# A change to a kernel

A Trainium2 kernel in Tile. Each change is traced through the code before it is run; then its result is given, and at the end why.

## The inputs

From the reference program:

~~~python
D_MODEL = 1024
BATCH = 1
SEQ = 1024
DEPTH = 2
GRID_W = 64
CHUNK = 128
Q_BLOCK = 128
D_A = D_MODEL // 2
H_A = 8
HD_A = D_A // H_A
D_B = D_MODEL // 2
HEAD_DIM = 64
H_B = D_B // HEAD_DIM
KV_HEADS = 2
Q_PER_KV = H_B // KV_HEADS
D_KV = KV_HEADS * HEAD_DIM
ROPE_AXIS_DIM = HEAD_DIM // 2
ROPE_THETA = 10000.0
EPS = 1e-6
SPLITS = (D_A, D_A, D_A, D_B, D_KV, D_KV, D_B)
D_IN = sum(SPLITS)
D_MIX = D_A + D_B
DEPTH_2 = 1
N_MIXERS = 4
NORM_EPS = 1e-6
GLA_HEADS = 4
GLA_DK = D_MODEL // 2
GLA_DV = D_MODEL
GLA_RANK = 16
GLA_TAU = 16.0
GLA_CHUNK = 64
GLA_IN = 2 * GLA_DK + 2 * GLA_DV + GLA_RANK
RWKV_HEAD = 64
RWKV_HEADS = D_MODEL // RWKV_HEAD
RWKV_DECAY_RANK = 64
RWKV_A_RANK = 64
RWKV_GATE_RANK = 128
RWKV_GN_EPS = 64e-5
RWKV_SHIFT_MIXES = 6
SB_HEADS = 16
SB_HEAD_DIM = D_MODEL // SB_HEADS
SB_BLOCK = 128
ML_HEADS = 4
ML_DK = D_MODEL // 2
ML_DV = D_MODEL
ML_CHUNK = 64
ML_IN = 2 * ML_DK + 2 * ML_DV + 2 * ML_HEADS
FFN_DIM = 2816
CONV_WIDTH = 3
def setup_inputs(seed=0):
    out = dict(first_inputs(seed))
    for name, value in second_inputs(seed + 1).items():
        if name != "x":
            out[name + "_2"] = value
    return out
def setup_inputs(seed=0):
    import zlib
    import numpy as np
    out = dict(_drawn_inputs(seed))
    spreads = {}
    factors = {'ln_a_b': 2.915,
     'q_norm_g': 8.0,
     'k_norm_g': 8.0,
     'l0_norm1_2': 3.939,
     'l0_gla_b_alpha_2': 3.648,
     'l0_gla_out_norm_2': 8.0,
     'l0_norm2_2': 6.1,
     'l0_ffn_conv_b_2': 6.28,
     'final_norm_2': 2.891}
    for name, (base, spread) in spreads.items():
        noise = np.random.default_rng([zlib.crc32(name.encode()), seed]).standard_normal(out[name].shape)
        drawn = base * np.exp(spread * noise) if base else spread * noise
        out[name] = jnp.asarray(drawn.astype(out[name].dtype))
    for name, factor in factors.items():
        out[name] = (out[name] * factor).astype(out[name].dtype)
    return out
~~~

## The kernel

This version passes the check below. Parts that the changes do not touch are left out, as marked.

~~~python
from contextlib import ExitStack
import numpy as np
import concourse.bass as bass
import concourse.tile as tile
from concourse import mybir
F32 = mybir.dt.float32
F32R = mybir.dt.float32r
U32 = mybir.dt.uint32
AF = mybir.ActivationFunctionType
ALU = mybir.AluOpType
AX = mybir.AxisListType
PSUM = bass.MemoryType.PSUM
DRAM = bass.MemoryType.DRAM
EPS = 1e-6
NT = 8
KT = 8
FT = 22
N_WARM = 20
def build(tc, a):
    nc = tc.nc
    seq = [0]
    def T(pool, shape, tag, dt=F32, bufs=None):
        seq[0] += 1
        return pool.tile(shape, dt, tag=tag, name=f"{tag}_{seq[0]}", bufs=bufs)
    def opened(stack, name, side="left"):
        return stack.enter_context(tc.tile_pool(name=name, bufs=1, side=side, reuse_waits="tile"))
    def opened_psum(stack, name):
        return stack.enter_context(tc.tile_pool(name=name, bufs=1, space=PSUM, reuse_waits="tile"))
    def tt(out, in0, in1, op, eng=None):
        (eng or nc.vector).tensor_tensor(out=out, in0=in0, in1=in1, op=op)
    def stt(out, in0, scalar, in1, op0, op1):
        nc.vector.scalar_tensor_tensor(out=out, in0=in0, scalar=scalar, in1=in1, op0=op0, op1=op1)
    def mm(out, lhsT, rhs, start, stop):
        nc.tensor.matmul(out, lhsT, rhs, start=start, stop=stop)
    def act(out, in_, func, **kw):
        nc.scalar.activation(out=out, in_=in_, func=func, **kw)
    def load(out, in_):
        nc.sync.dma_start(out=out, in_=in_)
    def split(hi, lo, src, on_act=False):
        if on_act:
            nc.scalar.copy(hi, src)
        else:
            nc.vector.tensor_copy(hi, src)
        tt(lo, src, hi, ALU.subtract)
    top = ExitStack()
    top.enter_context(tc.manual_schedule(engines={mybir.EngineType.PE}))
    cst = opened(top, "cst")
    dram = top.enter_context(tc.tile_pool(name="dram", bufs=1, space=DRAM))
    ident = T(cst, [128, 128], "ident")
    load(ident, a["cst"][:, 0:128])
    identr = T(cst, [128, 128], "identr", F32R)
    nc.vector.tensor_copy(identr, ident)
    nhalf = T(cst, [128, 8], "nhalf")
    nc.vector.memset(nhalf, -0.5)
    def rstd_of(ss, n=1):
        v = T(cst, [128, n], f"ve{n}", bufs=4)
        nc.vector.tensor_scalar(out=v, in0=ss, scalar1=EPS, scalar2=None, op0=ALU.add)
        r = T(cst, [128, n], f"rs{n}", bufs=4)
        tt(r, v, nhalf[:, 0:n], ALU.pow, nc.gpsimd)
        return r
    def bcast(p, src, n, tag, bufs=1):
        t = T(p, [128, n], tag, bufs=bufs)
        load(t, src.broadcast_to([128, n]))
        return t
    xpool = opened(top, "xpool")
    def big(dt=F32R):
        return T(xpool, [128, 8192], "X", dt, bufs=2)
    def hT_half():
        return big().rearrange("p (s k t) -> p s k t", s=2, k=KT)
    class Weights:
        def __init__(self, names, p, p5, n5):
            self.p, self.p5, self.n5 = p, p5, n5
            self.chunks = [a[m][i] for m in names for i in range(a[m].shape[0])]
            self.done = []
            self.at = 0
        def get(self, n=1, ahead=4, on_act=False):
            i, self.at = self.at, self.at + n
            self.fill(ahead, on_act)
            return self.done[i:i + n]
        def fill(self, ahead, on_act=False):
            while len(self.done) < min(self.at + ahead, len(self.chunks)):
                i = len(self.done)
                raw = T(self.p, [128, 1024], "raw", bufs=2)
                load(raw, self.chunks[i])
                if i < self.n5 and (i - self.n5) % 8 > 2:
                    w = T(self.p5, [128, 2, 1024], "w5", F32R, bufs=5)
                else:
                    w = T(self.p, [128, 2, 1024], "w", F32R, bufs=3)
                split(w[:, 0], w[:, 1], raw, on_act)
                self.done.append(w)
    def to_T(src, dst, c0, ps_pool, n, k0=0):
        for j in range(0, n, 4):
            ps = T(ps_pool, [128, 4, 128], "tr", bufs=2)
            for k in range(4):
                nc.tensor.transpose(ps[:, k], src[:, (j + k) * 128:(j + k + 1) * 128], ident)
            split(dst[:, 0, k0 + j:k0 + j + 4, c0:c0 + 128],
                  dst[:, 1, k0 + j:k0 + j + 4, c0:c0 + 128], ps, on_act=True)
    def norm_scale(xt, xn, g):
        ss = T(cst, [128, 1], "ss", bufs=4)
        act(xn, xt, AF.Square, scale=1.0 / 32, accum_out=ss)
        r = rstd_of(ss)
        stt(xn, xt, r, g, ALU.mult, ALU.mult)
    def steps3(ps, L, R, ks, first, last):
        for k in ks:
            mm(ps, L(k, 0), R(k, 0), k == first, False)
            mm(ps, L(k, 0), R(k, 1), False, False)
            mm(ps, L(k, 1), R(k, 0), False, k == last)
    def mm3(ps, L, R, n):
        steps3(ps, L, R, range(n), 0, n - 1)
    def stat(hT, t):
        h, c = hT[t // 4], (t % 4) * 128
        return lambda k, s: h[:, s, k, c:c + 128]
    def wcols(ws, ncol):
        per = 1024 // ncol
        v = [w.rearrange("p s (k c) -> p s k c", c=ncol) for w in ws]
        return lambda k, s: v[k // per][:, s, k % per, :]
    def tok(src, t):
        return src[t * 128:(t + 1) * 128, :]
    class Norms:
        def __init__(self, src, g, tile, ps_pool, ahead=2):
            self.src, self.g, self.tile, self.ps, self.ahead = src, g, tile, ps_pool, ahead
            self.raw, self.ready, self.at, self.hT = [], [], 0, None
        def fetch(self):
            xt = self.tile("xt")
            load(xt, tok(self.src, len(self.raw)))
            self.raw.append(xt)
        def start(self):
            t = len(self.ready)
            if t < NT:
                if t == len(self.raw):
                    self.fetch()
                xn = self.tile("xn")
                norm_scale(self.raw[t], xn, self.g)
                self.ready.append(xn)
        def next(self):
            if self.at == NT:
                return
            if self.hT is None:
                self.hT = [hT_half(), hT_half()]
            while len(self.ready) < min(NT, self.at + self.ahead):
                self.start()
            t, self.at = self.at, self.at + 1
            to_T(self.ready[t], self.hT[t // 4], (t % 4) * 128, self.ps, KT)
            self.start()
    x_cur = a["x"]
    sW = ExitStack()
    pW = opened(top, "pW")
    W = Weights(["w_in0", "w_out0", "w_in1", "w_out1", "gla_w_in", "gla_w_out", "w_up", "w_down"],
                pW, opened(sW, "pW5"), 94)
    g_pre = T(cst, [128, 1024], "gpre")
    for l in range(2):
        sP = ExitStack()
        psL = opened_psum(sP, f"psA{l}")
        def tr(dt=F32):
            return T(psL, [128, 4, 128], "tr", dt, bufs=2)
        x_new = T(dram, [1024, 1024], f"x{l}")
        q_d = T(dram, [1024, 512], f"q{l}")
        y_d = T(dram, [1024, 512], f"y{l}")
        gb_d = T(dram, [512, 1024], f"gb{l}")
        sE = ExitStack()
        pE = opened(sE, f"pE{l}", "right")
        vn = [T(pE, [128, NT, 512], f"vn{s}", F32R) for s in range(2)]
        sN = ExitStack()
        pN = opened(sN, f"pN{l}", "right")
        norms = Norms(x_cur, g_pre, lambda tag: T(pN, [128, 1024], tag, bufs=2), psL)
        if l == 0:
            norms.fetch()
            load(g_pre, a["pre_g"][0:1, :].broadcast_to([128, 1024]))
            warm = tr()
            for _ in range(N_WARM):
                mm(warm[:, 0], ident, ident, True, True)
            norms.start()
            ws = W.get(4, 0, True)
            norms.start()
        else:
            ws = W.get(4)
        norms.next()
        hT = norms.hT
        lng = bcast(pE, a["ln_a_g"][l:l + 1, :], 512, "lng")
        lnb = bcast(pE, a["ln_a_b"][l:l + 1, :], 512, "lnb")
        sb = T(pE, [128, 8], "sb")
        load(sb, a["sb"][l])
        def token_block(ws, ncol, use, after=None, mid=None):
            for t in range(NT):
                ps = T(psL, [128, 512], "mm", bufs=6)[:, 0:ncol]
                for ks in (range(0, 4), range(4, KT)):
                    steps3(ps, stat(hT, t), wcols(ws, ncol), ks, 0, KT - 1)
                    if mid is not None and ks[0] == 0:
                        mid(t)
                use(t, ps)
                if after is not None:
                    after(t)
        def use_v(t, ps):
            st = T(pE, [128, 6], "bn", bufs=2)
            nc.vector.bn_stats(out=st, in_=ps)
            mv = T(pE, [128, 2], "mv", bufs=2)
            nc.vector.bn_aggr(out=mv, in_=st)
            r = rstd_of(mv[:, 1:2])
            v1 = T(pE, [128, 512], "t1", bufs=4)
            stt(v1, ps, mv[:, 0:1], lng, ALU.subtract, ALU.mult)
            stt(v1, v1, r, lnb, ALU.mult, ALU.add)
            split(vn[0][:, t], vn[1][:, t], v1, on_act=True)
        token_block(ws, 512, use_v, lambda t: norms.next(), lambda t: t == 0 and norms.next())
        sN.close()
        sY = ExitStack()
        pY = opened(sY, f"pY{l}", "right")
        yA = T(pY, [128, NT, 512], "yA")
        wsT = W.get()[0]
        def spatial(h):
            ps = T(psL, [128, 512], "mm", bufs=6)
            mm3(ps, lambda k, s: wsT[:, s, h * 128:h * 128 + 128],
                lambda k, s: vn[s][:, :, h * 64:h * 64 + 64], 1)
            act(yA[:, :, h * 64:h * 64 + 64], ps.rearrange("p (c d) -> p c d", d=64),
                AF.Identity, bias=sb[:, h:h + 1])
        late = []
        def use_g(t, ps):
            th = T(pE, [128, 512], "t1", bufs=4)
            act(th, ps, AF.Tanh, scale=0.5)
            stt(th, th, 1.0, ps, ALU.add, ALU.mult)
            late.append((t, th))
            if t >= 1:
                while late:
                    i, x = late.pop(0)
                    stt(yA[:, i], x, 0.5, yA[:, i], ALU.mult, ALU.mult)
        def after_g(t):
            if t == 0:
                for h in range(8):
                    spatial(h)
        token_block(W.get(4), 512, use_g, after_g)
        def use_u(t, ps):
            tt(yA[:, t], ps, yA[:, t], ALU.mult)
            load(tok(y_d, t), yA[:, t])
        token_block(W.get(4), 512, use_u)
        sY.close()
        sE.close()
        sR = ExitStack()
        pR = opened(sR, f"pR{l}", "right")
        Kst = T(pR, [128, 2, 2, 1024], "K", F32R)
        V = T(pR, [128, NT, 2, 192], "V", F32R)
        sT_ = ExitStack()
        pT = opened(sT_, f"pT{l}", "right")
        cs = T(pT, [128, 2, NT, 64], "cs")
        load(cs, a["rope"])
        tab = T(pT, [128, 2, 2, NT, 64], "tab")
        for i, (nm, sc) in enumerate((("q_norm_g", 0.125), ("k_norm_g", 1.0))):
            g = bcast(pT, a[nm][l:l + 1, :], 64, "g64")
            gsw = T(pT, [128, 64], "gsw")
            gv, sv = (x.rearrange("p (b u i) -> p b u i", u=2, i=16) for x in (g, gsw))
            for u in range(2):
                nc.vector.tensor_copy(sv[:, :, u], gv[:, :, 1 - u])
            for j, x in enumerate((g, gsw)):
                stt(tab[:, i, j], cs[:, j], sc, x.unsqueeze(1).broadcast_to([128, NT, 64]), ALU.mult, ALU.mult)
        def rope(dst, ps, n, i, t):
            sq = T(pT, [128, n * 64], f"sq{n}", bufs=2)
            act(sq, ps, AF.Square, scale=0.125)
            hv = lambda x: x.rearrange("p (h d) -> p h d", d=64)
            s = T(pT, [128, n], f"s{n}", bufs=2)
            nc.vector.tensor_reduce(out=s, in_=hv(sq), axis=AX.X, op=ALU.add)
            r = rstd_of(s, n)
            qn = T(pT, [128, n * 64], f"qn{n}", bufs=2)
            tt(hv(qn), hv(ps), r.unsqueeze(2).broadcast_to([128, n, 64]), ALU.mult)
            tt(hv(dst), hv(qn), tab[:, i, 0, t].unsqueeze(1).broadcast_to([128, n, 64]), ALU.mult)
            w4 = lambda x: x.rearrange("p (h b u i) -> p h b u i", b=2, u=2, i=16)
            st4 = tab[:, i, 1, t].rearrange("p (b u i) -> p b u i", u=2, i=16)
            for u in range(2):
                tt(w4(sq)[:, :, :, u, :], w4(qn)[:, :, :, 1 - u, :],
                   st4[:, :, u, :].unsqueeze(1).broadcast_to([128, n, 2, 16]), ALU.mult, nc.gpsimd)
            tt(dst, dst, sq, ALU.add)
        def use_q(t, ps):
            qr = T(pT, [128, 512], "t1", bufs=2)
            rope(qr, ps, 8, 0, t)
            load(tok(q_d, t), qr)
        token_block(W.get(4), 512, use_q)
        kds = {}
        def use_kv(t, ps):
            vv = ps[:, 128:256].rearrange("p (v d) -> p v d", d=64)
            nc.scalar.copy(V[:, t, :, 0:64], vv)
            tt(V[:, t, :, 64:128], vv, V[:, t, :, 0:64], ALU.subtract)
            nc.scalar.copy(V[:, t, :, 128:192], V[:, t, :, 0:64])
            kr = T(pT, [128, 128], "kr", bufs=2)
            rope(kr, ps[:, 0:128], 2, 1, t)
            kd = kds[t] = T(pT, [128, 2, 2, 2, 64], "kd", F32R, bufs=3)
            kb = kr.rearrange("p (v d) -> p v d", d=64).unsqueeze(2).broadcast_to([128, 2, 2, 64])
            nc.vector.tensor_copy(kd[:, 0], kb)
            tt(kd[:, 1], kb, kd[:, 0], ALU.subtract)
        def turn_k(t):
            kd = kds.pop(t)
            pk = tr(F32R)
            for s in range(2):
                for v in range(2):
                    nc.tensor.transpose(pk[:, s * 2 + v], kd[:, s, v].rearrange("p e d -> p (e d)"), identr)
            nc.scalar.copy(Kst[:, :, :, t * 128:t * 128 + 128], pk.rearrange("p (s v) t -> p s v t", s=2))
        token_block(W.get(2), 256, use_kv, lambda t: turn_k(t - 2) if t >= 2 else None)
        ws = W.get(4)
        for hf in range(2):
            for j in range(4):
                ps = T(psL, [128, 512], "mm", bufs=6)
                mm3(ps, wcols(ws[j:j + 1], 128), lambda k, s: hT[hf][:, s, k, :], KT)
                th = T(pT, [128, 512], "t1", bufs=2)
                act(th, ps, AF.Tanh, scale=0.5)
                stt(th, th, 1.0, ps, ALU.add, ALU.mult)
                load(gb_d[j * 128:(j + 1) * 128, hf * 512:hf * 512 + 512], th)
                if kds:
                    turn_k(min(kds))
        sT_.close()
        sP.close()
        sB = ExitStack()
        psL = opened_psum(sB, f"psB{l}")
        pB = opened(sB, f"pB{l}", "right")
        pQ = opened(sB, f"pQ{l}", "right")
        g_post = bcast(cst, a["post_g"][l:l + 1, :], 1024, "gpost")
        g_pre = bcast(cst, a["pre_g"][1:2, :] if l == 0 else a["norm1"], 1024, "gpre")
        XB = big(F32).rearrange("p (u k) -> p u k", u=8)
        XA = big().rearrange("p (u s k h t) -> p u s k h t", u=8, s=2, k=2, h=2)
        qf, ya = XB[:, 7, 0:512], XB[:, 7, 512:1024]
        count = [0, 0]
        qss, qTs, Ps, gbs, pos, yTs = {}, {}, {}, {}, {}, {}
        def prep_load(qt):
            load(qf, tok(q_d, qt))
            gbs[qt] = T(pB, [128, 4, 128], "gb", bufs=2)
            load(gbs[qt], gb_d[:, qt * 128:qt * 128 + 128].rearrange("(j p) t -> p j t", p=128))
            qs = qss[qt] = T(pQ, [128, 8, 2, 64], "qs", F32R)
            split(qs[:, :, 0], qs[:, :, 1], qf.rearrange("p (h d) -> p h d", d=64))
        def prep_turn(g):
            qt, kv = divmod(g, 2)
            qT = qTs[g] = T(pQ, [128, 4, 128], "qT", F32R, bufs=2)
            pq = tr(F32R)
            for k in range(4):
                nc.tensor.transpose(pq[:, k], qss[qt][:, 4 * kv + k].rearrange("p s d -> p (s d)"), identr)
            nc.scalar.copy(qT, pq)
        def scores(g):
            qt, kv = divmod(g, 2)
            sm = T(pQ, [128, 4], "sm", bufs=3)
            P = {}
            for hh in (0, 2, 1, 3):
                ps = T(psL, [128, 1024], "S", bufs=2)
                for c in range(2):
                    for s in range(2):
                        mm(ps[:, 512 * c:512 * c + 512], qTs[g][:, hh],
                           Kst[:, s, kv, 512 * c:512 * c + 512], s == 0, s == 1)
                    if c == 0:
                        yield
                nm = T(pQ, [128, 1], "nm", bufs=4)
                nc.vector.reduce_max(out=nm, in_=ps, axis=AX.X, negate=True)
                P[hh] = XB[:, count[1] % 7]
                count[1] += 1
                act(P[hh], ps, AF.Exp, bias=nm, accum_out=sm[:, hh:hh + 1])
                if hh == 3:
                    ri = T(pQ, [128, 4], "ri", bufs=3)
                    nc.vector.reciprocal(ri, sm)
                    rb = T(pQ, [128, 4, 64], "rb")
                    nc.vector.tensor_copy(rb, ri.unsqueeze(2).broadcast_to([128, 4, 64]))
                    Ps[g] = P, rb
                yield
        def turn(g, u):
            qt, kv = divmod(g, 2)
            P, rb = Ps[g]
            pr, k2 = divmod(u, 4)
            ptr = tr().rearrange("p (k e) t -> p k e t", k=2)
            for k in range(2):
                for e in range(2):
                    kt = 2 * k2 + k
                    nc.tensor.transpose(ptr[:, k, e], P[pr + 2 * e][:, kt * 128:kt * 128 + 128], ident)
            PT = XA[:, count[0] % 8]
            count[0] += 1
            split(PT[:, 0], PT[:, 1], ptr, on_act=True)
            return PT
        def gate(g):
            qt, kv = divmod(g, 2)
            rb = Ps[g][1]
            pr_ = tr()[:, 0:2]
            for j in range(2):
                nc.tensor.transpose(pr_[:, j], rb[:, 2 * j:2 * j + 2].rearrange("p h d -> p (h d)"), ident)
            gr = gbs[qt][:, 2 * kv:2 * kv + 2]
            stt(gr, gr, 0.5, pr_, ALU.mult, ALU.mult)
        def attend(g, u, PT):
            qt, kv = divmod(g, 2)
            pr, k2 = divmod(u, 4)
            if k2 == 0:
                pos[pr] = T(psL, [128, 512], "po", bufs=1)[:, 0:256]
            po = pos[pr]
            for k in range(2):
                kt = 2 * k2 + k
                for s in range(2):
                    mm(po, V[:, kt, kv, pr * 64:pr * 64 + 128], PT[:, s, k].rearrange("p h t -> p (h t)"),
                       kt == 0 and s == 0, kt == 7 and s == 1)
            if k2 == 3:
                mine, other = slice(64 * pr, 64 * pr + 64), slice(64 - 64 * pr, 128 - 64 * pr)
                ol = T(pB, [128, 256], "ol")
                nc.scalar.copy(ol[mine], po[other])
                tt(ol[mine], po[mine], ol[mine], ALU.add)
                gr = gbs[qt][mine, 2 * kv:2 * kv + 2]
                tt(gr, ol[mine].rearrange("p (j t) -> p j t", j=2), gr, ALU.mult)
                if kv == 1 and pr == 1:
                    yb = yTs[qt, 1] = T(pB, [128, 2, 4, 128], "yb", F32R)
                    split(yb[:, 0], yb[:, 1], gbs.pop(qt), on_act=True)
        def turn_ya(qt):
            load(ya, tok(y_d, qt))
            yTs[qt, 0] = T(pB, [128, 2, 4, 128], "ya", F32R)
            to_T(ya, yTs[qt, 0], 0, psL, 4)
        def project(qt):
            xt = T(pB, [128, 1024], "xt")
            load(xt, tok(x_cur, qt))
            tmp = T(pB, [128, 1024], "tmp")
            ss = T(cst, [128, 2], "ss2", bufs=2)
            for c in range(2):
                ps = T(psL, [128, 512], "o", bufs=1)
                for k in range(KT):
                    steps3(ps, lambda k, s: yTs[qt, k // 4][:, s, k % 4, :], wcols(wo[4 * c:4 * c + 4], 512),
                           [k], 0, KT - 1)
                    if k < KT - 1:
                        yield
                sl = slice(512 * c, 512 * c + 512)
                act(tmp[:, sl], ps, AF.Square, scale=1.0 / 32, accum_out=ss[:, c:c + 1])
                tt(tmp[:, sl], ps, g_post[:, sl], ALU.mult)
                if c == 1:
                    s = T(cst, [128, 1], "ss", bufs=4)
                    tt(s, ss[:, 0:1], ss[:, 1:2], ALU.add)
                    r = rstd_of(s)
                    stt(xt, tmp, r, xt, ALU.mult, ALU.add)
                    load(tok(x_new, qt), xt)
                yield
        wo = W.get(8)
        prep_load(0)
        prep_turn(0)
        prep_turn(1)
        for _ in scores(0):
            pass
        lag, proj, queue = [], None, []
        for g in range(2 * NT):
            qt, kv = divmod(g, 2)
            nxt = scores(g + 1) if g + 1 < 2 * NT else iter(())
            if kv == 0 and qt + 1 < NT:
                prep_load(qt + 1)
            for u in range(8):
                PT = turn(g, u)
                next(nxt, None)
                if u == 1:
                    gate(g)
                if u == 5 and g + 2 < 2 * NT:
                    prep_turn(g + 2)
                if kv == 0 and u == 2 and qt > 0:
                    queue.append(project(qt - 1))
                if queue and next(queue[0], 0) == 0:
                    queue.pop(0)
                    if queue:
                        next(queue[0])
                if kv == 1 and u == 7:
                    turn_ya(qt)
                lag.append((g, u, PT))
                if len(lag) > 2:
                    attend(*lag.pop(0))
        queue.append(project(NT - 1))
        while lag:
            attend(*lag.pop(0))
        for p in queue:
            for _ in p:
                pass
        sB.close()
        sR.close()
        x_cur = x_new
    x_new = T(dram, [1024, 1024], "xg")
    y_d = T(dram, [1024, 1024], "yg")
    sH = ExitStack()
    pY = opened(sH, "pY", "right")
    yTs = {0: [T(pY, [128, 2, 4, 128], f"yT{j}", F32R) for j in range(2)]}
    sG = ExitStack()
    pG = opened(sG, "pG", "right")
    pG4 = opened(sG, "pG4", "right")
    psG = opened_psum(sG, "psG")
    aT = T(pG, [33, 1024], "aT")
    nc.vector.memset(aT[32:33], 1.0)
    wup = T(pG, [33, 512], "wup")
    load(wup, a["w_alpha_up"])
    tri = T(pG, [128, 128], "tri")
    load(tri, a["cst"][:, 128:256])
    mask = T(pG, [128, 128], "mask")
    load(mask, a["cst"][:, 256:384])
    was = T(pG, [128, 1536], "kk", F32R)[:, 0:1024].rearrange("p (k c) -> p k c", k=8)
    def f4(dt=F32):
        return T(pG4, [128, NT, 128], "f4", dt, bufs=5)
    norms = Norms(x_cur, g_pre, lambda tag: f4().rearrange("p t i -> p (t i)"), psG)
    norms.start()
    norms.start()
    on = bcast(cst, a["gla_out_norm"], 1024, "gpost")
    def gmm(n=512):
        return T(psG, [128, 512], "mm", bufs=2)[:, 0:n]
    def split_alpha():
        wal = f4()
        load(wal, a["w_alpha_down"])
        nc.vector.tensor_copy(was, wal)
        tt(was[:, :, 16:32], wal[:, :, 16:32], was[:, :, 0:16], ALU.subtract)
    def alpha_low():
        for hf in range(2):
            ps = gmm()
            for k in range(KT):
                for s in range(2):
                    mm(ps, was[:, k], hT[hf][:, s, k, :], k == 0 and s == 0, k == KT - 1 and s == 1)
            nc.scalar.copy(aT[0:32, hf * 512:hf * 512 + 512], ps[0:32])
    def log_decay(h):
        z = T(psG, [128, NT, 128], "big")
        for t in range(NT):
            mm(z[:, t], aT[:, t * 128:t * 128 + 128], wup[:, h * 128:h * 128 + 128], True, True)
        la = f4()
        act(la, z, AF.Abs)
        act(la, la, AF.Exp, scale=-1.0)
        act(la, la, AF.Ln, bias=1.0)
        stt(la, z, 0.0, la, ALU.min, ALU.subtract)
        return la
    ch = lambda x: x.rearrange("p t (c i) -> p t c i", c=2)
    def decays(la):
        bT = T(psG, [128, NT, 128], "big")
        for i in range(NT):
            mm(bT[:, i], la[:, i], tri, True, True)
        eb, enb, ek = f4(), f4(), f4()
        act(enb, bT, AF.Exp, scale=-1.0)
        bl = T(pG, [128, NT, 2, 1], "bl")
        nc.vector.tensor_copy(bl, ch(bT)[:, :, :, 63:64])
        tt(ch(ek), bl.broadcast_to([128, NT, 2, 64]), ch(bT), ALU.subtract)
        act(ek, ek, AF.Exp)
        act(eb, bT, AF.Exp)
        eA = T(pG, [128, NT, 1], "eA")
        eB = T(pG, [128, NT, 1], "eB")
        eAB = T(pG, [128, NT, 1], "eAB")
        nc.vector.tensor_copy(eA, eb[:, :, 63:64])
        nc.vector.tensor_copy(eB, eb[:, :, 127:128])
        tt(eAB, eA, eB, ALU.mult)
        return eb, enb, ek, eA, eB, eAB
    def chunks(h, v, rs, kT, sT, q128, eAB):
        S = None
        for t in range(NT):
# ... lines 532 to 538 left out
            if t < NT - 1:
# ... lines 540 to 544 left out
                S = Sn
            ss = T(cst, [128, 1], "ss", bufs=4)
            y = T(pG, [128, 256], "y", bufs=2)
            act(y, po, AF.Square, scale=1.0 / 16, accum_out=ss)
            r = rstd_of(ss)
            stt(y, po, r, on[:, h * 256:h * 256 + 256], ALU.mult, ALU.mult)
            stt(y, y, 0.5, rs[t], ALU.mult, ALU.mult)
            load(y_d[t * 128:t * 128 + 128, h * 256:h * 256 + 256], y)
            yield
    ws = W.get(2, 6)
    split_alpha()
    norms.next()
    norms.next()
    hT = norms.hT
    for h in range(4):
        if h:
            ws = W.get(2, 6)
            la = log_decay(h)
        v = []
        for t in range(NT):
            if h == 0 and t == 6:
                alpha_low()
                la = log_decay(0)
            ps = gmm(256)
            mm3(ps, stat(hT, t), wcols(ws, 256), KT)
            v.append(T(pG, [128, 256], "v", bufs=8))
            nc.scalar.copy(v[t], ps)
            if h == 0:
                norms.next()
            elif t == 3:
                dec = decays(la)
        if h == 0:
            dec = decays(la)
        eb, enb, ek, eA, eB, eAB = dec
        kk = T(pG, [128, 1536], "kk").rearrange("p (t c i) -> p t c i", t=NT, c=3)
        ke = f4()
        ws = W.get(1, 6)
        for hf in range(2):
            ps = gmm().rearrange("p (t i) -> p t i", t=4)
            mm3(ps.rearrange("p t i -> p (t i)"), wcols(ws, 128), lambda k, s: hT[hf][:, s, k, :], KT)
# ... lines 585 to 592 left out
        ws = W.get(1, 6)
        for hf in range(2):
# ... lines 595 to 608 left out
        ws = W.get(2, 6)
        for t in range(NT):
# ... lines 611 to 625 left out
            elif t > 1:
                next(run)
            if h == 3 and t == 4:
                y0 = f4().rearrange("p t i -> p (t i)")
                load(y0, tok(y_d, 0))
            elif h == 3 and t > 5:
                to_T(y0[:, 512 * (t - 6):], yTs[0][t - 6], 0, psG, 4)
    sG.close()
    pH = opened(sH, "pH", "right")
    psH = opened_psum(sH, "psH")
    g_pre = bcast(cst, a["norm2"], 1024, "gpre")
    hT = [hT_half(), hT_half()]
    wo = W.get(8, 0)
    def turn_y(t):
        y = yrs.pop(t)
        yTs[t] = [T(pH, [128, 2, 4, 128], f"yT{j}", F32R, bufs=2) for j in range(2)]
        for j in range(2):
            to_T(y[:, 512 * j:], yTs[t][j], 0, psH, 4)
            yield
    def turn_x(t):
        xn = T(pH, [128, 1024], "xn", bufs=3)
        norm_scale(xts.pop(t), xn, g_pre)
        for j in (0, 4):
            to_T(xn[:, 128 * j:], hT[t // 4], (t % 4) * 128, psH, 4, j)
            yield
# ... lines 651 to 658 left out
        xt = xts[t] = T(pH, [128, 1024], "xt", bufs=3)
# ... lines 660 to 672 left out
    xn = T(cst, [128, 1024], "gpost")
# ... lines 674 to 676 left out
    x_cur = x_new
# ... lines 678 to 687 left out
    cv = {}
    def up_mm(ps, w, hf):
        mm3(ps[:, 512 * hf:512 * hf + 512], w, lambda k, s: hT[hf][:, s, k, :], KT)
    def up_use(n, ps):
        i, g = divmod(n, 2)
        j = i + FT * g
        c = cv[g] = T(pU, [128, 1024], f"c{g}")
        act(c, ps, AF.Identity, scale=cw[:, j, 2:3], bias=cb[:, j:j + 1])
        stt(c[:, 1:], ps[:, :1023], cw[:, j, 1:2], c[:, 1:], ALU.mult, ALU.add)
        stt(c[:, 2:], ps[:, :1022], cw[:, j, 0:1], c[:, 2:], ALU.mult, ALU.add)
        if g == 1:
            th = T(pU, [128, 1024], "th")
            act(th, cv[0], AF.Tanh, scale=0.5)
            stt(th, th, 1.0, cv[0], ALU.add, ALU.mult)
            stt(gs[:, i], th, 0.5, cv[1], ALU.mult, ALU.mult)
    def gsplit(n):
        gT = gX[:, n % 4]
        split(gT[:, 0], gT[:, 1], gs[:, n % FT])
        return gT
    first = [(wcols(W.get(1, 2), 128), T(psU, [128, 1024], "u", bufs=3)) for _ in range(3)]
    for hf in range(2):
        for n, (w, ps) in enumerate(first):
            up_mm(ps, w, hf)
            if hf == 0 and n == 1:
                to_T(xn, hT[1], 384, psU, KT)
            if hf == 1:
                up_use(n, ps)
    for n in range(3, 2 * FT):
        w = wcols(W.get(1, 2), 128)
        ps = T(psU, [128, 1024], "u", bufs=3)
        up_mm(ps, w, 0)
        if n == 2 * FT - 1:
            gX = big().rearrange("p (u s k) -> p u s k", u=4, s=2)
            gTs = [gsplit(k) for k in range(2)]
        up_mm(ps, w, 1)
        up_use(n, ps)
    sU.close()
    sD = ExitStack()
    pD = opened(sD, "pD", "right")
    psD = opened_psum(sD, "psD")
    acc = big(F32).rearrange("p (t c) -> p t c", t=NT)
    load(acc, x_cur.rearrange("(t p) c -> p t c", p=128))
    gf = bcast(cst, a["final_norm"], 1024, "gpre")
    n = 0
    last = 4
    ssd = T(pD, [128, 2, NT], "ssd")
    def finish(t):
        ss = T(cst, [128, 1], "ss", bufs=4)
        tt(ss, ssd[:, 0, t:t + 1], ssd[:, 1, t:t + 1], ALU.add)
        r = rstd_of(ss)
        stt(acc[:, t], acc[:, t], r, gf, ALU.mult, ALU.mult)
        load(tok(a["out"], t), acc[:, t])
    for c in range(2):
        ps = [T(psD, [128, 512], "d", bufs=8) for t in range(NT)]
        gT, ww = {}, {}
        def down(t, ks):
            steps3(ps[t], lambda k, s: gT[k][:, s, t * 128:t * 128 + 128], lambda k, s: ww[k][:, s], ks, 0, FT - 1)
# ... lines 745 to 769 left out
def _rope_tables():
    inv = np.float32(10000.0) ** (-np.arange(0, 32, 2, dtype=np.float32) / np.float32(32))
    s = np.arange(1024)
    row, col = (s // 64).astype(np.float32), (s % 64).astype(np.float32)
    ar, ac = row[:, None] * inv[None, :], col[:, None] * inv[None, :]
    cos = np.concatenate([np.cos(ar), np.cos(ar), np.cos(ac), np.cos(ac)], 1)
    sin = np.concatenate([-np.sin(ar), np.sin(ar), -np.sin(ac), np.sin(ac)], 1)
    t = np.stack([cos, sin]).astype(np.float32).reshape(2, 8, 128, 64)
    return np.ascontiguousarray(t.transpose(2, 0, 1, 3))
def _constants():
    i = np.arange(128)
    same = (i[:, None] // 64) == (i[None, :] // 64)
    le = i[:, None] <= i[None, :]
    return np.concatenate([np.eye(128), (same & le) / 16.0, le], 1).astype(np.float32)
def _cols(w, n):
    k, c = w.shape[0] // 128, w.shape[1] // n
    per = 1024 // n
    return w.reshape(k // per, per, 128, c, n).transpose(3, 0, 2, 1, 4).reshape(c * (k // per), 128, 1024)
def pack(inputs):
    f = {k: np.asarray(v) for k, v in inputs.items()
         if not k.startswith(("l1_", "l2_", "l3_"))}
    d = {"x": f["x"][0], "cst": _constants(), "rope": _rope_tables()}
    for n in ("pre_g", "post_g", "ln_a_g", "ln_a_b", "q_norm_g", "k_norm_g"):
        d[n] = f[n]
    d["sb"] = f["spatial_b"].transpose(0, 2, 1)
    for l in range(2):
        w = f["w_in"][l]
        u, v, g, q, k, vv, gb = np.split(w, [512, 1024, 1536, 2048, 2176, 2304], axis=1)
        ws = f["spatial_w"][l].transpose(2, 0, 1).reshape(1, 128, 1024)
        d[f"w_in{l}"] = np.concatenate([_cols(v, 512), ws, _cols(g, 512), _cols(u, 512), _cols(q, 512),
                                        _cols(w[:, 2048:2304], 256), _cols(gb, 128)])
        d[f"w_out{l}"] = _cols(f["w_out"][l], 512)
    w = f["l0_gla_w_in_2"]
    parts = []
    for h in range(4):
        parts += [_cols(w[:, 1024 + 256 * h:1280 + 256 * h], 256), _cols(w[:, 512 + 128 * h:640 + 128 * h], 128),
                  _cols(w[:, 128 * h:128 * h + 128], 128), _cols(w[:, 2048 + 256 * h:2304 + 256 * h], 256)]
    d["gla_w_in"] = np.concatenate(parts)
    down = w[:, 3072:3088].reshape(8, 128, 16).transpose(1, 0, 2)
    d["w_alpha_down"] = np.concatenate([down, down, np.zeros((128, 8, 96), np.float32)], 2)
    up = f["l0_gla_w_alpha_up_2"]
    d["w_alpha_up"] = np.concatenate([up, up, f["l0_gla_b_alpha_2"][None]])
# ... lines 812 to 822 left out
def kernel(**inputs):
    import concourse.bacc as _bacc
    from concourse.bass_utils import run_bass_kernel_spmd as _run
    nc = _bacc.Bacc("TRN2", target_bir_lowering=False, num_devices=1)
    arrays = pack(inputs)
    aps = {k: nc.dram_tensor(k, v.shape, mybir.dt.from_np(v.dtype), kind="ExternalInput").ap()
           for k, v in arrays.items()}
    aps["out"] = nc.dram_tensor("out", (1024, 1024), F32, kind="ExternalOutput").ap()
    with tile.TileContext(nc) as tc:
        build(tc, aps)
    r = _run(nc, [arrays], core_ids=[0])
    return r.results[0]["out"][None]
~~~

## The check

Each version is built for the chip and then run in the instruction-level simulator with its race detector on. The run must end, and the outputs must be finite and agree with the reference within bounds. A version can fail by a data race, a semaphore race, a deadlock, NaN or inf, wrong values, a read of memory that it has not written, or a refusal by the build. The simulator fills memory that was never written with NaN and refuses most reads of bytes that still belong to an earlier tile. Tile gives a tile its slot at its first write; tiles of one tag take their slots in the order in which the code first writes them, while other ready work may be reordered; a deadlock over slots is found when the kernel is built.

## Change 1, to the kernel above

~~~diff
--- before.py
+++ after.py
@@ -95,9 +95,9 @@
                 nc.tensor.transpose(ps[:, k], src[:, (j + k) * 128:(j + k + 1) * 128], ident)
             split(dst[:, 0, k0 + j:k0 + j + 4, c0:c0 + 128],
                   dst[:, 1, k0 + j:k0 + j + 4, c0:c0 + 128], ps, on_act=True)
-    def norm_scale(xt, xn, g):
+    def norm_scale(xt, xn, g, junk=None):
         ss = T(cst, [128, 1], "ss", bufs=4)
-        act(xn, xt, AF.Square, scale=1.0 / 32, accum_out=ss)
+        act(xn if junk is None else junk, xt, AF.Square, scale=1.0 / 32, accum_out=ss)
         r = rstd_of(ss)
         stt(xn, xt, r, g, ALU.mult, ALU.mult)
     def steps3(ps, L, R, ks, first, last):
@@ -117,30 +117,34 @@
     def tok(src, t):
         return src[t * 128:(t + 1) * 128, :]
     class Norms:
-        def __init__(self, src, g, tile, ps_pool, ahead=2):
+        def __init__(self, src, g, tile=None, ps_pool=None, ahead=2):
             self.src, self.g, self.tile, self.ps, self.ahead = src, g, tile, ps_pool, ahead
-            self.raw, self.ready, self.at, self.hT = [], [], 0, None
-        def fetch(self):
-            xt = self.tile("xt")
+            self.raw, self.ready, self.at, self.hT = [], [], 0, []
+        def fetch(self, xt=None):
+            xt = self.tile("xt") if xt is None else xt
             load(xt, tok(self.src, len(self.raw)))
             self.raw.append(xt)
-        def start(self):
+        def start(self, xn=None, junk=None):
             t = len(self.ready)
             if t < NT:
                 if t == len(self.raw):
                     self.fetch()
-                xn = self.tile("xn")
-                norm_scale(self.raw[t], xn, self.g)
+                xn = self.tile("xn") if xn is None else xn
+                norm_scale(self.raw[t], xn, self.g, junk)
                 self.ready.append(xn)
+        def turn(self, j):
+            if self.at % 4 == 0 and j == 0:
+                self.hT.append(hT_half())
+            t = self.at
+            to_T(self.ready[t][:, 512 * j:], self.hT[t // 4], (t % 4) * 128, self.ps, 4, 4 * j)
+            self.at += j
         def next(self):
             if self.at == NT:
                 return
-            if self.hT is None:
-                self.hT = [hT_half(), hT_half()]
             while len(self.ready) < min(NT, self.at + self.ahead):
                 self.start()
-            t, self.at = self.at, self.at + 1
-            to_T(self.ready[t], self.hT[t // 4], (t % 4) * 128, self.ps, KT)
+            self.turn(0)
+            self.turn(1)
             self.start()
     x_cur = a["x"]
     sW = ExitStack()
@@ -148,6 +152,7 @@
     W = Weights(["w_in0", "w_out0", "w_in1", "w_out1", "gla_w_in", "gla_w_out", "w_up", "w_down"],
                 pW, opened(sW, "pW5"), 94)
     g_pre = T(cst, [128, 1024], "gpre")
+    norms = Norms(x_cur, g_pre)
     for l in range(2):
         sP = ExitStack()
         psL = opened_psum(sP, f"psA{l}")
@@ -162,7 +167,7 @@
         vn = [T(pE, [128, NT, 512], f"vn{s}", F32R) for s in range(2)]
         sN = ExitStack()
         pN = opened(sN, f"pN{l}", "right")
-        norms = Norms(x_cur, g_pre, lambda tag: T(pN, [128, 1024], tag, bufs=2), psL)
+        norms.tile, norms.ps = lambda tag: T(pN, [128, 1024], tag, bufs=2), psL
         if l == 0:
             norms.fetch()
             load(g_pre, a["pre_g"][0:1, :].broadcast_to([128, 1024]))
@@ -172,9 +177,9 @@
             norms.start()
             ws = W.get(4, 0, True)
             norms.start()
+            norms.next()
         else:
             ws = W.get(4)
-        norms.next()
         hT = norms.hT
         lng = bcast(pE, a["ln_a_g"][l:l + 1, :], 512, "lng")
         lnb = bcast(pE, a["ln_a_b"][l:l + 1, :], 512, "lnb")
@@ -200,7 +205,7 @@
             stt(v1, ps, mv[:, 0:1], lng, ALU.subtract, ALU.mult)
             stt(v1, v1, r, lnb, ALU.mult, ALU.add)
             split(vn[0][:, t], vn[1][:, t], v1, on_act=True)
-        token_block(ws, 512, use_v, lambda t: norms.next(), lambda t: t == 0 and norms.next())
+        token_block(ws, 512, use_v, lambda t: norms.next(), lambda t: l == t == 0 and norms.next())
         sN.close()
         sY = ExitStack()
         pY = opened(sY, f"pY{l}", "right")
@@ -218,12 +223,12 @@
             act(th, ps, AF.Tanh, scale=0.5)
             stt(th, th, 1.0, ps, ALU.add, ALU.mult)
             late.append((t, th))
-            if t >= 1:
+            if t >= 2:
                 while late:
                     i, x = late.pop(0)
                     stt(yA[:, i], x, 0.5, yA[:, i], ALU.mult, ALU.mult)
         def after_g(t):
-            if t == 0:
+            if t == 1:
                 for h in range(8):
                     spatial(h)
         token_block(W.get(4), 512, use_g, after_g)
@@ -239,7 +244,7 @@
         V = T(pR, [128, NT, 2, 192], "V", F32R)
         sT_ = ExitStack()
         pT = opened(sT_, f"pT{l}", "right")
-        cs = T(pT, [128, 2, NT, 64], "cs")
+        cs = T(cst, [128, 1024], "gpost").rearrange("p (j t d) -> p j t d", j=2, t=NT)
         load(cs, a["rope"])
         tab = T(pT, [128, 2, 2, NT, 64], "tab")
         for i, (nm, sc) in enumerate((("q_norm_g", 0.125), ("k_norm_g", 1.0))):
@@ -251,7 +256,7 @@
             for j, x in enumerate((g, gsw)):
                 stt(tab[:, i, j], cs[:, j], sc, x.unsqueeze(1).broadcast_to([128, NT, 64]), ALU.mult, ALU.mult)
         def rope(dst, ps, n, i, t):
-            sq = T(pT, [128, n * 64], f"sq{n}", bufs=2)
+            sq = T(pT, [128, n * 64], f"sq{n}", bufs=n // 4 or 1)
             act(sq, ps, AF.Square, scale=0.125)
             hv = lambda x: x.rearrange("p (h d) -> p h d", d=64)
             s = T(pT, [128, n], f"s{n}", bufs=2)
@@ -266,42 +271,60 @@
                 tt(w4(sq)[:, :, :, u, :], w4(qn)[:, :, :, 1 - u, :],
                    st4[:, :, u, :].unsqueeze(1).broadcast_to([128, n, 2, 16]), ALU.mult, nc.gpsimd)
             tt(dst, dst, sq, ALU.add)
-        def use_q(t, ps):
-            qr = T(pT, [128, 512], "t1", bufs=2)
-            rope(qr, ps, 8, 0, t)
-            load(tok(q_d, t), qr)
-        token_block(W.get(4), 512, use_q)
         kds = {}
         def use_kv(t, ps):
             vv = ps[:, 128:256].rearrange("p (v d) -> p v d", d=64)
             nc.scalar.copy(V[:, t, :, 0:64], vv)
             tt(V[:, t, :, 64:128], vv, V[:, t, :, 0:64], ALU.subtract)
             nc.scalar.copy(V[:, t, :, 128:192], V[:, t, :, 0:64])
-            kr = T(pT, [128, 128], "kr", bufs=2)
+            kr = T(pT, [128, 128], "kr")
             rope(kr, ps[:, 0:128], 2, 1, t)
-            kd = kds[t] = T(pT, [128, 2, 2, 2, 64], "kd", F32R, bufs=3)
-            kb = kr.rearrange("p (v d) -> p v d", d=64).unsqueeze(2).broadcast_to([128, 2, 2, 64])
-            nc.vector.tensor_copy(kd[:, 0], kb)
-            tt(kd[:, 1], kb, kd[:, 0], ALU.subtract)
+            kd = kds[t] = T(pT, [128, 2, 128], "kd", F32R, bufs=3)
+            split(kd[:, 0], kd[:, 1], kr)
         def turn_k(t):
             kd = kds.pop(t)
-            pk = tr(F32R)
+            pk = tr(F32R)[:, 0:2]
             for s in range(2):
-                for v in range(2):
-                    nc.tensor.transpose(pk[:, s * 2 + v], kd[:, s, v].rearrange("p e d -> p (e d)"), identr)
-            nc.scalar.copy(Kst[:, :, :, t * 128:t * 128 + 128], pk.rearrange("p (s v) t -> p s v t", s=2))
+                nc.tensor.transpose(pk[:, s], kd[:, s], identr)
+            for v in range(2):
+                for e in range(2):
+                    nc.scalar.copy(Kst[64 * e:64 * e + 64, :, v, t * 128:t * 128 + 128], pk[64 * v:64 * v + 64])
         token_block(W.get(2), 256, use_kv, lambda t: turn_k(t - 2) if t >= 2 else None)
+        qTs, qss = {}, {}
+        def use_q(t, ps):
+            qr = T(pT, [128, 512], "t1", bufs=2)
+            rope(qr, ps, 8, 0, t)
+            if t == 0:
+                qss[0] = T(pT, [128, 8, 2, 64], "qs", F32R)
+                split_q(0, qr)
+            else:
+                load(tok(q_d, t), qr)
+        def split_q(qt, q):
+            split(qss[qt][:, :, 0], qss[qt][:, :, 1], q.rearrange("p (h d) -> p h d", d=64))
+        def prep_turn(g):
+            qt, kv = divmod(g, 2)
+            qT = qTs[g] = T(pR, [128, 4, 128], "qT", F32R, bufs=2)
+            pq = tr(F32R)
+            for k in range(4):
+                nc.tensor.transpose(pq[:, k], qss[qt][:, 4 * kv + k].rearrange("p s d -> p (s d)"), identr)
+            nc.scalar.copy(qT, pq)
+        token_block(W.get(4), 512, use_q, lambda t: kds and turn_k(min(kds)))
         ws = W.get(4)
-        for hf in range(2):
-            for j in range(4):
-                ps = T(psL, [128, 512], "mm", bufs=6)
-                mm3(ps, wcols(ws[j:j + 1], 128), lambda k, s: hT[hf][:, s, k, :], KT)
-                th = T(pT, [128, 512], "t1", bufs=2)
-                act(th, ps, AF.Tanh, scale=0.5)
-                stt(th, th, 1.0, ps, ALU.add, ALU.mult)
-                load(gb_d[j * 128:(j + 1) * 128, hf * 512:hf * 512 + 512], th)
-                if kds:
-                    turn_k(min(kds))
+        def gate_b(u, ps, th):
+            hf, j = 1 - u // 4, u % 4
+            for k in range(0, KT, 2):
+                steps3(ps, wcols(ws[j:j + 1], 128), lambda k, s: hT[hf][:, s, k, :], range(k, k + 2), 0, KT - 1)
+                if k < KT - 2:
+                    yield
+            act(th, ps, AF.Tanh, scale=0.5)
+            stt(th, th, 1.0, ps, ALU.add, ALU.mult)
+            load(gb_d[j * 128:(j + 1) * 128, hf * 512:hf * 512 + 512], th)
+            yield
+        for u in range(6):
+            for _ in gate_b(u, T(psL, [128, 512], "mm", bufs=6), T(pT, [128, 512], "t1", bufs=2)):
+                pass
+            if u in (1, 2):
+                prep_turn(u - 1)
         sT_.close()
         sP.close()
         sB = ExitStack()
@@ -310,24 +333,20 @@
         pQ = opened(sB, f"pQ{l}", "right")
         g_post = bcast(cst, a["post_g"][l:l + 1, :], 1024, "gpost")
         g_pre = bcast(cst, a["pre_g"][1:2, :] if l == 0 else a["norm1"], 1024, "gpre")
+        XA = big().rearrange("p (u s k h t) -> p u s k h t", u=8, s=2, k=2, h=2)
         XB = big(F32).rearrange("p (u k) -> p u k", u=8)
-        XA = big().rearrange("p (u s k h t) -> p u s k h t", u=8, s=2, k=2, h=2)
         qf, ya = XB[:, 7, 0:512], XB[:, 7, 512:1024]
         count = [0, 0]
-        qss, qTs, Ps, gbs, pos, yTs = {}, {}, {}, {}, {}, {}
+        Ps, gbs, pos, yTs = {}, {}, {}, {}
         def prep_load(qt):
-            load(qf, tok(q_d, qt))
             gbs[qt] = T(pB, [128, 4, 128], "gb", bufs=2)
-            load(gbs[qt], gb_d[:, qt * 128:qt * 128 + 128].rearrange("(j p) t -> p j t", p=128))
-            qs = qss[qt] = T(pQ, [128, 8, 2, 64], "qs", F32R)
-            split(qs[:, :, 0], qs[:, :, 1], qf.rearrange("p (h d) -> p h d", d=64))
-        def prep_turn(g):
-            qt, kv = divmod(g, 2)
-            qT = qTs[g] = T(pQ, [128, 4, 128], "qT", F32R, bufs=2)
-            pq = tr(F32R)
-            for k in range(4):
-                nc.tensor.transpose(pq[:, k], qss[qt][:, 4 * kv + k].rearrange("p s d -> p (s d)"), identr)
-            nc.scalar.copy(qT, pq)
+            for j in (0, 2):
+                load(gbs[qt][:, j:j + 2], gb_d[128 * j:128 * j + 256, qt * 128:qt * 128 + 128]
+                     .rearrange("(j p) t -> p j t", p=128))
+            if qt:
+                load(qf, tok(q_d, qt))
+                qss[qt] = T(pQ, [128, 8, 2, 64], "qs", F32R)
+                split_q(qt, qf)
         def scores(g):
             qt, kv = divmod(g, 2)
             sm = T(pQ, [128, 4], "sm", bufs=3)
@@ -420,18 +439,21 @@
                     stt(xt, tmp, r, xt, ALU.mult, ALU.add)
                     load(tok(x_new, qt), xt)
                 yield
-        wo = W.get(8)
+        wo = W.get(8, 0)
         prep_load(0)
-        prep_turn(0)
-        prep_turn(1)
-        for _ in scores(0):
-            pass
-        lag, proj, queue = [], None, []
+        units = [gate_b(6, T(psL, [128, 512], "o", bufs=1), T(pB, [128, 1024], "xt")[:, 0:512]),
+                 gate_b(7, T(psL, [128, 512], "po", bufs=1), T(pB, [128, 1024], "tmp")[:, 0:512])]
+        for i, _ in enumerate(scores(0)):
+            next(units[i // 4])
+        norms = Norms(x_new, g_pre, ps_pool=psL)
+        lag, queue = [], []
         for g in range(2 * NT):
             qt, kv = divmod(g, 2)
             nxt = scores(g + 1) if g + 1 < 2 * NT else iter(())
             if kv == 0 and qt + 1 < NT:
                 prep_load(qt + 1)
+            if g == 2 * NT - 1:
+                W.fill(4, True)
             for u in range(8):
                 PT = turn(g, u)
                 next(nxt, None)
@@ -450,12 +472,17 @@
                 lag.append((g, u, PT))
                 if len(lag) > 2:
                     attend(*lag.pop(0))
+                if g == 2 * NT - 1 and u in (1, 3, 5):
+                    i = u // 2 + 1
+                    norms.fetch(XB[:, i])
+                    norms.start(XB[:, i], XB[:, 3 if i < 3 else 4])
         queue.append(project(NT - 1))
         while lag:
             attend(*lag.pop(0))
         for p in queue:
-            for _ in p:
-                pass
+            for i, _ in enumerate(p):
+                if p is queue[-1] and i % 2 and i < 13:
+                    norms.turn(i // 2 % 2)
         sB.close()
         sR.close()
         x_cur = x_new
@@ -479,9 +506,7 @@
     was = T(pG, [128, 1536], "kk", F32R)[:, 0:1024].rearrange("p (k c) -> p k c", k=8)
     def f4(dt=F32):
         return T(pG4, [128, NT, 128], "f4", dt, bufs=5)
-    norms = Norms(x_cur, g_pre, lambda tag: f4().rearrange("p t i -> p (t i)"), psG)
-    norms.start()
-    norms.start()
+    norms.tile, norms.ps = lambda tag: f4().rearrange("p t i -> p (t i)"), psG
     on = bcast(cst, a["gla_out_norm"], 1024, "gpost")
     def gmm(n=512):
         return T(psG, [128, 512], "mm", bufs=2)[:, 0:n]
@@ -553,8 +578,6 @@
             yield
     ws = W.get(2, 6)
     split_alpha()
-    norms.next()
-    norms.next()
     hT = norms.hT
     for h in range(4):
         if h:
~~~

### Trace

1. The diff, in order.
 - `norm_scale`: optional `junk` output for the Square.
 - `Norms`: caller-supplied buffers; `turn(j)`; `hT` becomes a list grown one X tile at a time; one object lives across phases.
 - Layer head: `next()` only for l=0; `mid` only for l=0; the spatial step moves to t=1.
 - `cs` moves to cst tag `gpost`; `sq2` drops to one buffer.
 - K/V block now runs before Q; `kd` is halved; `Kst` is filled by four half-partition copies; `qT` moves to pR; `qss[0]` is in pT.
 - `gate_b(u)`: units 0..5 in psA, units 6 and 7 later, in psB banks `o` and `po`.
 - XA/XB are declared in swapped order; `prep_load` loads gb in two halves and skips `qf` for qt=0.
 - `W.get(8, 0)`, `W.fill(4, True)` at g=15; norms started in XB rows and turned during the last `project`.
 - GLA: its own norm start is removed.

2. `norm_scale` and `Norms`. With junk None the code is the old one. `turn(0)` at at=0 or 4 appends an X tile. `turn(1)` adds 1 to `at`. `to_T(..., 4, 4*j)` writes k0..k0+3, so two calls fill k=0..7. Layer 0: `next` before the block gives at=1, `mid` at=2, after t=0 at=3, after t=1 at=4, after t=2 token tile 4. Tile 4 is needed at t=4, so the order holds. `hT = norms.hT` is the same list that grows.

3. The drain of layer 0. `project` yields 8 per c, 16 in all. The turns occur at i=1,3,5,7,9,11 with j = `i // 2 % 2` = 0,1,0,1,0,1, so three tiles are turned and at=3. Does hT[0] find a slot? XA's last readers are the attends, all emitted before. hT[1] is first written in layer 1 after t=1, when XB's rows 1..3 have been read. Layer 1: after t=0 tile 3, after t=1 tile 4, after t=4 tile 7; each precedes its use. This closes.

4. The XB rows at g=15. `scores(15)` takes counts 60..63, modulo 7: 4, 5, 6, 0. Fetches use rows 1, 2, 3; junk is row 3 twice, then row 4. Row 4 is P[0], read by pr=0 turns u=0..3, and the third start comes after u=5. No live P is overwritten. Source rows x_new 0..2 come from `project(0..2)`, long emitted.

5. `cs` in `gpost`: 2·8·64 = 1024 elements, the tile's width. It is read only in building `tab`, before `g_post` is loaded. It closes.

6. Kst. `kd[:, s]` is [128, (v d)]; its transpose puts v at partitions 64v. The copies write `Kst[64e:64e+64, :, v, ...]` from `pk[64v:64v+64]`, shape [64, 2, 128] on both sides. ScalarE may read PSUM and write SBUF, and a differing start partition is already used by `ol[mine]` from `po[other]`. Each Kst half receives what the doubled kd gave.

7. Who supplies the weights for the reordered blocks? `Weights` hands chunks out strictly by `self.at`. pack's order is v (0..3), ws (4), g (5..8), u (9..12), then `_cols(q, 512), _cols(w[:, 2048:2304], 256)`: q at 13..16, kv at 17, 18, gb at 19..22. No hunk touches this printed line. The new code calls `token_block(W.get(2), 256, use_kv, ...)` first, so it receives 13 and 14, half of q's rows laid out 512 wide and read as 256 wide. Q then receives 15..18: the rest of q plus both kv chunks. K, V and Q are all wrong, yet finite. The gb chunks remain correct. This is a certain value fault.

8. Weight slots. Tag `w` holds i%8 in {6, 7, 0}, `w5` the rest. wo is chunks 23..30; 27, 28, 29 wait for 19, 20, 21, and 30 waits for 22. `gate_b(6)` reads chunk 21 and `gate_b(7)` chunk 22; neither needs a wo chunk, and the first project comes later. No cycle. `W.fill(4, True)` asks for 31..34, which wait on `project(6)`/`project(7)` reads; PE does not need them first.

9. X slots for `scores(0)`. hT[1]'s last reader is `gate_b(3)`; hT[0] is read until `gate_b(7)`. XB is written first, by the first Exp, and hT[1]'s slot is already free. XA is first written in `turn(0, 0)`, after `gate_b(7)`. No cycle, with slots given at first write from those that are free.

10. PSUM in psB: S 4 banks, tr 2, po 1, o 1: 8. Units 6 and 7 use o and po, later reused by project and attend after their Tanh and stt reads. Each unit has its own bank, so its start flag clears only its own group; the Trainium skill's PSUM page says such a clear reaches the whole bank in the written quadrants. `scores(0)` gives 8 yields; units[0] takes i=0..3, units[1] i=4..7. `gate_b` yields after k=0, 2, 4 and after the load, so the fourth `next` completes it.

11. Does gb_d hold its data before it is read? `gate_b`: `hf, j = 1 - u // 4, u % 4`.
 - u=0..3: hf=1, columns 512..1023, all j.
 - u=4, 5: hf=0, j=0, 1: rows 0..255, columns 0..511.
 - u=6, 7: hf=0, j=2, 3: rows 256..511, columns 0..511.
 The code then runs `wo = W.get(8, 0)`, `prep_load(0)`, and only afterwards makes `units` and advances them. `prep_load(0)` has j=0 and j=2: the second load reads `gb_d[256:512, 0:128]`. Those bytes are written by `gate_b(6)` and `gate_b(7)`, both emitted later.

12. Could the dependency tracking turn this round? It orders by code order: the read comes first, and the unit's store becomes a write that waits for that read. `gb_d` is a fresh DRAM tile per layer, tags `gb0` and `gb1`, so nothing wrote these rows before. The memory was never written and holds NaN in the simulator. Splitting the load by j only makes the j=0 half correct.

13. Where these rows lead. `gate(1)` multiplies `gbs[0][:, 2:4]` by 0.5 and the reciprocal sums; `attend` for g=1 multiplies it into the gate tile; `yb` carries it into `project(0)`. All 128 tokens of x_new's first tile depend on it, and through them the next layer's attention. No finite-making step stands between.

14. Remaining places. `qss[0]` is written at t=0 and read by `prep_turn(0)`, `prep_turn(1)` at u=1, 2, before pT closes. q_d's first token tile is neither stored nor loaded. `qT` has two slots; qTs[2] comes after `scores(0)`. In GLA the three turned tiles plus `norms.next()` at t=0..4 finish all eight before `alpha_low` at t=6. The left-out lines of chunks and pack decide none of this. The pool total cannot be formed.

15. Weighing. Two certain faults stand: the weight chunks handed out in the wrong order (finite wrong values) and the read of half the gate tile before its store. The second puts NaN on the way, so a value comparison would not be the first to object. The same fault could be reported as a read of unwritten memory, but the bytes are NaN-filled DRAM within a tile partly written, so non-finite values are the expected symptom.

Verdict before the run: it produces NaN or inf (chance of passing: 2 in 100).

### Result

The version produced NaN or inf.

~~~text
NonfiniteError: gb0_8_84 has 32768 nan elements, 100%
~~~

## Trying a fix

Step 11 found it: `gb0_8_84` is layer 0's DRAM tile `gb_d`, and 32768 is 256 x 128, `prep_load(0)`'s j=2 load, read before units 6 and 7 store it. Step 7's swapped weight chunks also stand, so `pack` needs K/V before Q.

~~~diff
--- before.py
+++ after.py
@@ -441,9 +441,9 @@
                 yield
         wo = W.get(8, 0)
-        prep_load(0)
         units = [gate_b(6, T(psL, [128, 512], "o", bufs=1), T(pB, [128, 1024], "xt")[:, 0:512]),
                  gate_b(7, T(psL, [128, 512], "po", bufs=1), T(pB, [128, 1024], "tmp")[:, 0:512])]
         for i, _ in enumerate(scores(0)):
             next(units[i // 4])
+        prep_load(0)
         norms = Norms(x_new, g_pre, ps_pool=psL)
         lag, queue = [], []
@@ -820,6 +820,6 @@
         u, v, g, q, k, vv, gb = np.split(w, [512, 1024, 1536, 2048, 2176, 2304], axis=1)
         ws = f["spatial_w"][l].transpose(2, 0, 1).reshape(1, 128, 1024)
-        d[f"w_in{l}"] = np.concatenate([_cols(v, 512), ws, _cols(g, 512), _cols(u, 512), _cols(q, 512),
-                                        _cols(w[:, 2048:2304], 256), _cols(gb, 128)])
+        d[f"w_in{l}"] = np.concatenate([_cols(v, 512), ws, _cols(g, 512), _cols(u, 512),
+                                        _cols(w[:, 2048:2304], 256), _cols(q, 512), _cols(gb, 128)])
         d[f"w_out{l}"] = _cols(f["w_out"][l], 512)
     w = f["l0_gla_w_in_2"]
~~~

Eight `next` calls finish both units and their stores, so both gate loads now read written rows; `scores(0)` needs no gate tile, and `gate(0)` comes later. In `pack`, K/V takes chunks 13 and 14 and Q takes 15..18, with the total and gb's 19..22 unchanged. No tile is added. The remaining risk is a fault hidden behind this early NaN, in the weight slots, the reused XB rows or the growing `hT` list. Chance of passing: 84 in 100.

The patched version passed the check.

The pass confirms that both edits together close the read and leave correct values; neither hunk was tested alone, and the patched version was not run on a chip. It cures both faults. The j=0 half of the first gate load, whose rows units 4 and 5 had stored, also gives up its place before `scores(0)`. Moving only the j=2 load would have kept it there.

## Why change 1 failed

A load is ordered only after the stores that stand before it in code order, and DRAM never written reads as NaN; both follow from the check's rules and from the dependency tracking. Before the change all eight gate units stood before `prep_load(0)`, so every row was stored. A chip would be harmed too: HBM would supply whatever it held and the gates would be wrong.

The second fault has its own rule. `Weights` hands chunks out by position alone, so blocks must draw in the order that `pack` writes. Before the change Q drew before K/V, as `pack` had it.

The trace in hindsight. The forecast before the first run was right. Step 11 decided it by listing which `gate_b` units store rows 256..511 of columns 0..511 and placing them after `prep_load(0)`; step 12 closed the way out through dependency tracking.

The build finished, which bears out steps 8 and 9, that the slots form no cycle, and settles the pool total left open in step 14. The spread of NaN to the output in step 13 was not seen, since the first run named only the DRAM tile. The wrong values of step 7 never showed in a run by themselves; the code alone bears that fault out, as the patched version mended both at once. The pass also agrees with the drain and XB row counts of steps 3 and 4.

To carry over. When producer units are deferred past a phase boundary to fill gaps, list the rows and columns that each unit stores and check that every load of them stands later in code order. When blocks that draw from a sequential weight stream are swapped, check that the packing order was swapped with them.
